# A change to a kernel

A Trainium2 kernel in Tile. Each change is traced through the code before it is run; then its result is given, and at the end why.

## The inputs

From the reference program:

~~~python
D_MODEL = 1024
BATCH = 1
SEQ = 2048
DEPTH = 1
DEC_BATCH = 1
DEC_SEQ = 64
PAST_LEN = 4096
CHUNK = 64
QBLK = 128
SB_HEADS = 8
SB_HEAD_DIM = 128
SB_WIDTH = SB_HEADS * SB_HEAD_DIM
POOL_WINDOWS = (2, 4, 8, 16)
POOL_GROUPS = len(POOL_WINDOWS)
POOL_WIDTH = D_MODEL
POOL_GROUP_DIM = POOL_WIDTH // POOL_GROUPS
POOL_BUF = max(POOL_WINDOWS) - 1
IN_COLS = 4 * SB_WIDTH + 2 * POOL_WIDTH + 2 * D_MODEL
EPS = 1e-6
kernel_name = "stickbreak_pool_gated_hybrid_step"
_drawn_inputs = setup_inputs
def setup_inputs(seed: int = 0) -> dict:
    key = jax.random.key(seed)
    ks = jax.random.split(key, 13)
    f = jnp.float32
    nrm = lambda k, s, sc: jax.random.normal(k, s, f) * sc
    return {
        "x_prompt": nrm(ks[0], (BATCH, SEQ, D_MODEL), 1.0),
        "x_sample": nrm(ks[1], (DEC_BATCH, DEC_SEQ, D_MODEL), 1.0),
        "cache_k": nrm(ks[2], (DEPTH, DEC_BATCH, PAST_LEN, SB_HEADS, SB_HEAD_DIM), 1.0),
        "cache_v": nrm(ks[3], (DEPTH, DEC_BATCH, PAST_LEN, SB_HEADS, SB_HEAD_DIM), 1.0),
        "state_pool": nrm(ks[4], (DEPTH, DEC_BATCH, POOL_BUF, POOL_WIDTH), 1.0),
        "norm_g": 1.0 + nrm(ks[5], (DEPTH, D_MODEL), 0.05),
        "w_in": nrm(ks[6], (DEPTH, D_MODEL, IN_COLS), D_MODEL ** -0.5),
        "w_pool": nrm(ks[7], (DEPTH, POOL_GROUPS, POOL_GROUP_DIM, POOL_GROUP_DIM), POOL_GROUP_DIM ** -0.5),
        "pool_scale": 1.0 + nrm(ks[8], (DEPTH, POOL_WIDTH), 0.1),
        "w_br_a": nrm(ks[9], (DEPTH, SB_WIDTH, D_MODEL), SB_WIDTH ** -0.5),
        "w_br_b": nrm(ks[10], (DEPTH, POOL_WIDTH, D_MODEL), POOL_WIDTH ** -0.5),
        "w_out": nrm(ks[11], (DEPTH, D_MODEL, D_MODEL), D_MODEL ** -0.5),
        "final_g": 1.0 + nrm(ks[12], (D_MODEL,), 0.05),
    }
def setup_inputs(seed=0):
    import zlib
    import numpy as np
    out = dict(_drawn_inputs(seed))
    spreads = {}
    factors = {'cache_k': 5.235}
    for name, (base, spread) in spreads.items():
        noise = np.random.default_rng([zlib.crc32(name.encode()), seed]).standard_normal(out[name].shape)
        drawn = base * np.exp(spread * noise) if base else spread * noise
        out[name] = __import__('jax').numpy.asarray(drawn.astype(out[name].dtype))
    for name, factor in factors.items():
        out[name] = (out[name] * factor).astype(out[name].dtype)
    return out
~~~

## The kernel

This version passes the check below. Parts that the changes do not touch are left out, as marked.

~~~python
from contextlib import ExitStack
import concourse.bass as bass
import concourse.tile as tile
from concourse import bass_utils, mybir
from concourse.masks import make_identity
from concourse._compat import with_exitstack
F32 = mybir.dt.float32
F32R = mybir.dt.float32r
AF = mybir.ActivationFunctionType
ALU = mybir.AluOpType
PSUM = bass.MemoryType.PSUM
DRAM = bass.MemoryType.DRAM
P = 128
D = 1024
KT = D // P
# ... lines 16 to 18 left out
DEC = 64
PAST = 4096
RA = SEQ // 2 + DEC
# ... lines 22 to 26 left out
SCALE = DH ** -0.5
NEG = -1e30
OFF_Q, OFF_K, OFF_V, OFF_GA, OFF_U, OFF_GB, OFF_M = (i * 1024 for i in range(7))
GROUPS_A = ((0, 512), (512, 256), (768, 320))
GROUPS_B = ((0, 512), (512, 512))
FINE_A = ((0, 256), (256, 256), (512, 256), (768, 320))
FINE_B = ((0, 256), (256, 256), (512, 256), (768, 256))
NR = 352
WFORMS = ("b11", "b21", "t2", "t1", "t3", "b22", "t4")
@with_exitstack
def kernel_body(
    ctx: ExitStack,
    tc: tile.TileContext,
    x_prompt, x_sample, cache_k, cache_v, state_pool, norm_g, w_in, w_pool,
    pool_scale, w_br_a, w_br_b, w_out, final_g,
# ... lines 42 to 47 stand in the diff
    kp, vp = k_prompt[0, 0], v_prompt[0, 0]
    ksm, vsm = k_sample[0, 0], v_sample[0, 0]
    win = w_in[0]
    dram = ctx.enter_context(tc.tile_pool(name="dram", bufs=1, space=DRAM))
    aT_d = dram.tile([D, R], F32, name="aT_d")
    bT_d = dram.tile([D, R], F32, name="bT_d")
    gb_d = dram.tile([D, R], F32, name="gb_d")
    sm_d = dram.tile([2 * D, R], F32, name="sm_d")
    mp_d = dram.tile([D, R], F32, name="mp_d")
    m_d = dram.tile([D, R], F32, name="m_d")
    tw_d = dram.tile([3, 4, D // 2, D // 2], F32, name="tw_d")
    const = ctx.enter_context(tc.tile_pool(name="const", bufs=1))
    ident = const.tile([P, P], F32, name="ident")
    make_identity(nc, ident)
    identr = const.tile([P, P], F32R, name="identr")
    rstd = const.tile([P, 17], F32, name="rstd")
    def split(hi, lo, src, eng=None):
        if eng == "v":
            nc.vector.tensor_copy(hi, src)
        else:
            nc.scalar.copy(hi, src)
        (nc.gpsimd if eng == "g" else nc.vector).tensor_tensor(lo, src, hi.bitcast(F32), op=ALU.subtract)
    def rsqrt_of_mean(out, ss, tmp):
        v = tmp[0]
        nc.vector.tensor_scalar(v, ss, 1.0 / D, EPS, op0=ALU.mult, op1=ALU.add)
        nc.scalar.activation(tmp[1], v, AF.Sqrt)
        nc.vector.reciprocal(out, tmp[1])
        nc.vector.tensor_tensor(tmp[1], out, out, op=ALU.mult)
        nc.vector.tensor_tensor(tmp[1], tmp[1], v, op=ALU.mult)
        nc.vector.tensor_scalar(tmp[1], tmp[1], -0.5, 1.5, op0=ALU.mult, op1=ALU.add)
        nc.vector.tensor_tensor(out, out, tmp[1], op=ALU.mult)
# ... lines 79 to 83 left out
    clock = [0.0]
    waiting = []
    def mm_ns(n):
        return max(107.0, n * 0.4167)
    def defer(delay, fn):
        waiting.append((clock[0] + delay, fn))
    def settle(final=False):
        for w in [w for w in waiting if final or w[0] <= clock[0]]:
            waiting.remove(w)
            clock[0] += w[1]() or 0.0
    def run(*gens):
        gens = [[g, t, 0.0] for g, t in gens if g is not None]
        while gens:
            g = min(gens, key=lambda x: x[2] / x[1])
            try:
                ns = next(g[0])
                g[2] += ns
                clock[0] += ns
            except StopIteration:
                gens.remove(g)
            settle()
    def chain(*gs):
        for g in gs:
            yield from g
    def take(gen, ns):
        t = 0.0
        while t < ns:
            try:
                d = next(gen)
            except StopIteration:
                return
            t += d
            yield d
    with ExitStack() as front:
        pool = front.enter_context(tc.tile_pool(name="front", bufs=1, side="left"))
        psum = front.enter_context(tc.tile_pool(name="fpsum", bufs=2, space=PSUM))
        sidex = ExitStack()
        side = sidex.enter_context(tc.tile_pool(name="side", bufs=1, side="right"))
        attx = ExitStack()
        attp = attx.enter_context(tc.tile_pool(name="attp", bufs=1, side="right"))
        def stage(name):
            return side.tile([P, 528], F32, name=name, tag="st", bufs=4)
        def outgoing(name):
            return pool.tile([P, 512], F32, name=name, tag="out", bufs=3)
        mask2 = side.tile([P, DEC], F32R, name="mask2")
        ident2 = side.tile([P, DEC], F32, name="ident2")
        pscale = side.tile([P, KT], F32, name="pscale")
        icnt = side.tile([P, 16], F32, name="icnt")
        hist = side.tile([P, KT, BUF], F32, name="hist")
        shist = side.tile([P, KT, BUF], F32, name="shist")
        ss = pool.tile([P, 17], F32, name="ss")
        sq = [pool.tile([P, 17], F32, name=f"sq{i}") for i in range(2)]
        nc.vector.memset(ss, 1.0)
        nc.scalar.activation(sq[0], ss, AF.Sqrt)
        hhi = pool.tile([P, KT, RA], F32R, name="hhi")
        hlo = pool.tile([P, KT, RA], F32R, name="hlo")
        def square_sum(c, b, m, xt):
            jk = attp.tile([P, 528], F32, name="jk", tag="be", bufs=8)
            acc = pool.tile([P, 1], F32, name="acc", tag="acc", bufs=4)
            nc.scalar.activation(jk[0:m, 0:512], xt[0:m, 0:512], AF.Square,
                                 accum_out=ss[0:m, c:c + 1] if b == 0 else acc[0:m])
            if b == 1:
                nc.vector.tensor_tensor(ss[0:m, c:c + 1], ss[0:m, c:c + 1], acc[0:m], op=ALU.add)
        def root(c0, n):
            rsqrt_of_mean(rstd[:, c0:c0 + n], ss[:, c0:c0 + n], [t[:, c0:c0 + n] for t in sq])
        def load_x(half, i, b, t):
# ... lines 150 to 205 stand in the diff
                    xt = stage("xs")
                    load_x(1, i, b, xt)
                    square_sum(9 + i, b, P, xt)
                yield 1.0
            root(9, 8)
        def build_h1(i0, i1):
            gain = norm_gain()
            for i in range(i0, i1):
                for b in range(2):
                    xt = attp.tile([P, 528], F32, name="xb", tag="be", bufs=8)
# ... lines 216 to 233 stand in the diff
                    for k in range(KT):
                        nc.tensor.matmul(ps[:, 0:n], whi[:, k], hhi[:, k, c0:c0 + n], start=k == 0, stop=False)
                        nc.tensor.matmul(ps[:, 0:n], whi[:, k], hlo[:, k, c0:c0 + n], start=False, stop=False)
                        nc.tensor.matmul(ps[:, 0:n], wlo[:, k], hhi[:, k, c0:c0 + n], start=False, stop=k == KT - 1)
                        if k == KT - 1:
                            evac(g, c0, n, ps)
                        if k % 2:
                            yield 6 * mm_ns(n)
        def groups_of(half):
            return GROUPS_A if half == 0 else GROUPS_B
        def slab_ns(half):
            return 24 * sum(mm_ns(n) for _, n in groups_of(half))
        def gate_evac(half, dst, row, silu):
            def evac(g, c0, n, ps):
                s = outgoing("sgm")
                nc.scalar.activation(s[:, 0:n], ps[:, 0:n], AF.Sigmoid)
                if silu:
                    nc.vector.tensor_tensor(s[:, 0:n], ps[:, 0:n], s[:, 0:n], op=ALU.mult)
                r0 = half * RA + c0
                nc.sync.dma_start(dst[row:row + P, r0:r0 + n], s[:, 0:n])
# ... lines 254 to 258 left out
        def pool_group(half, gi):
            w = WINDOWS[gi]
            groups = groups_of(half)
            parts, gates = {}, {}
            wraw = pool.tile([P, 2, 256], F32, name="wraw", tag="raw", bufs=3)
            nc.sync.dma_start(wraw, w_pool[0, gi].rearrange("(k p) c -> p k c", p=P))
            wphi = side.tile([P, 2, 256], F32R, name="wphi")
            wplo = side.tile([P, 2, 256], F32R, name="wplo")
            split(wphi, wplo, wraw)
            def pooled(hi, lo, t0, n, ext, start):
                cur, width = ext, 1
                while width < w:
                    nxt = side.tile([P, 528], F32, name=f"s{2 * width}")
                    c0 = BUF - w + 2 * width
                    nc.vector.tensor_tensor(nxt[:, c0:BUF + n], cur[:, c0:BUF + n],
                                            cur[:, c0 - width:BUF + n - width], op=ALU.add)
                    cur, width = nxt, width * 2
                b0 = w if start else 0
                if start:
                    nc.vector.tensor_tensor(cur[:, BUF:BUF + w], cur[:, BUF:BUF + w], icnt[:, 0:w], op=ALU.mult)
                    nc.vector.tensor_tensor(cur[:, BUF:BUF + w], cur[:, BUF:BUF + w], ext[:, BUF:BUF + w],
                                            op=ALU.subtract)
                res = cur[:, BUF + b0:BUF + n]
                nc.vector.scalar_tensor_tensor(res, res, 1.0 / w, ext[:, BUF + b0:BUF + n],
                                               op0=ALU.mult, op1=ALU.subtract)
                split(hi[:, t0:t0 + n], lo[:, t0:t0 + n], cur[:, BUF:BUF + n])
            def evac_u(s):
                c = gi * 2 + s
                def evac(g, c0, n, ps):
                    hi = side.tile([P, 512], F32R, name="phi", tag="qhi", bufs=3)
                    lo = side.tile([P, 512], F32R, name="plo", tag="qlo", bufs=3)
# ... lines 290 to 309 left out
                    if s == 1:
                        for t in range(2):
                            row, r0 = (gi * 2 + t) * P, half * RA + c0
# ... lines 313 to 317 left out
            def mapped(g, c0, n, s):
# ... lines 319 to 322 left out
                for k in range(2):
                    hi, lo = parts[k, g]
# ... lines 325 to 331 left out
                return 6 * mm_ns(n)
            yield from proj(groups, [(OFF_U + (gi * 2 + s) * P, evac_u(s)) for s in range(2)])
        def tail_out(c, src, dst):
            tr = psum.tile([P, 512], F32, name="tr")
            nc.tensor.transpose(tr[0:BUF, 0:P], src, ident)
            t = side.tile([P, P], F32, name="tl", tag="sgs", bufs=2)
            nc.scalar.copy(t[0:BUF], tr[0:BUF, 0:P])
            nc.sync.dma_start(dst[0, 0, :, c * P:(c + 1) * P], t[0:BUF])
            return 107.0
        def constants():
            nc.vector.tensor_copy(identr, ident)
            mtmp = side.tile([P, P], F32, name="mtmp", tag="sgs", bufs=2)
# ... lines 344 to 346 left out
            for src, dst in ((mtmp, mask2), (ident, ident2)):
                nc.vector.tensor_copy(dst[0:DEC], src[0:DEC, 0:DEC])
                nc.vector.tensor_copy(dst[DEC:P], src[DEC:P, DEC:P])
            for i in range(16):
                nc.gpsimd.memset(icnt[:, i:i + 1], 1.0 / (i + 1))
        def load_state():
            nc.sync.dma_start(pscale, pool_scale[0].rearrange("(c p) -> p c", p=P))
            sts = []
            for b in range(2):
                sts.append(stage("spool"))
                nc.sync.dma_start(sts[b][0:BUF, 0:512], state_pool[0, 0, :, b * 512:(b + 1) * 512])
            def turned():
                tr = psum.tile([P, 512], F32, name="tr")
                for c in range(KT):
                    nc.tensor.transpose(tr[:, c * 16:c * 16 + BUF], sts[c // 4][0:BUF, c % 4 * P:(c % 4 + 1) * P],
                                        ident[0:BUF, 0:BUF])
                nc.vector.tensor_copy(shist, tr[:, 0:P].rearrange("p (c b) -> p c b", c=KT)[:, :, 0:BUF])
# ... lines 364 to 371 left out
        def kchunk():
            return (attp.tile([P, 512], F32R, name="khi", tag="khi", bufs=4),
                    attp.tile([P, 512], F32R, name="klo", tag="klo", bufs=4))
        def vchunk():
            t = attp.tile([P, 2, 512], F32R, name="v", tag="v", bufs=4)
            return t[:, 0], t[:, 1]
        def natural(src, rows, dst):
            tr = psum.tile([P, 512], F32, name="tr")
            nt = (rows + P - 1) // P
            m = min(rows, P)
            for j in range(nt):
                nc.tensor.transpose(tr[0:m, j * P:(j + 1) * P], src[:, j * m:(j + 1) * m], ident)
            nat = outgoing("nat")
            nc.scalar.copy(nat[0:m, 0:nt * P], tr[0:m, 0:nt * P])
            for t in dst:
# ... lines 387 to 393 stand in the diff
            c0h = half * 2
            def staged(g, c0, n, ps):
                st = stage("kst")
                nc.scalar.copy(st[:, 0:n], ps[:, 0:n])
                return st, min(n, 1024 - c0), c0 // 512, c0 % 512
            def spill(kind, c, o, src):
                if half == 0:
                    if o == 0:
                        kvd[kind, hd, c] = dram.tile([P, 512], F32, name=f"{kind}d{hd}_{c}")
                    n = src.shape[-1]
                    nc.sync.dma_start(kvd[kind, hd, c][:, o:o + n], src)
            def evac_k(g, c0, n, ps):
                st, npr, c, o = staged(g, c0, n, ps)
                if o == 0:
                    out["k"][c0h + c] = kchunk()
                khi, klo = out["k"][c0h + c]
                split(khi[:, o:o + npr], klo[:, o:o + npr], st[:, 0:npr], "v")
                spill("k", c, o, st[:, 0:npr])
                if npr < n:
                    nc.sync.dma_start(sk_d[hd], st[:, npr:n])
                def rows():
                    r0 = half * 1024 + c0
                    natural(st[:, 0:npr], npr, [kp[r0:r0 + npr, hd, :]])
                    if npr < n:
                        natural(st[:, npr:n], DEC, [ksm[:, hd, :]])
                    return n * 0.85
                defer(6500 if fine else 2500, rows)
            def evac_v(g, c0, n, ps):
# ... lines 422 to 425 left out
                def rows():
                    r0 = half * 1024 + c0
                    nat = natural(st[:, 0:npr], npr, [vp[r0:r0 + npr, hd, :]])
                    split(vhi[:, o:o + npr], vlo[:, o:o + npr], nat[:, 0:npr], "v")
                    spill("v", c, o, nat[:, 0:npr])
                    if npr < n:
                        natural(st[:, npr:n], DEC, [vsm[:, hd, :], sv_d[hd]])
                    return n * 0.85
                defer(6500 if fine else 2500, rows)
            def evac_q(g, c0, n, ps):
                npr = min(n, 1024 - c0)
                blk, b0 = c0h + c0 // 512, c0 % 512
                if b0 == 0:
                    out["q"][blk] = (side.tile([P, 512], F32R, name="qhi", tag="qhi", bufs=3),
                                     side.tile([P, 512], F32R, name="qlo", tag="qlo", bufs=3))
                qhi, qlo = out["q"][blk]
                split(qhi[:, b0:b0 + npr], qlo[:, b0:b0 + npr], ps[:, 0:npr])
                if npr < n:
                    t = side.tile([P, P], F32, name="qsm", tag="sgs", bufs=2)
                    nc.scalar.copy(t[:, 0:DEC], ps[:, npr:n])
                    nc.sync.dma_start(sq_d[hd], t[:, 0:DEC])
            def evac_g(g, c0, n, ps):
                npr = min(n, 1024 - c0)
                blk, b0 = c0h + c0 // 512, c0 % 512
                if b0 == 0:
                    turn[0] += 1
                    out["g"][blk] = side.tile([P, 528], F32, name="sga", tag=f"s{2 << turn[0] % 4}")
                t = out["g"][blk][:, b0:b0 + npr]
                nc.scalar.activation(t, ps[:, 0:npr], AF.Sigmoid)
                nc.vector.tensor_tensor(t, ps[:, 0:npr], t, op=ALU.mult)
                if npr < n:
                    t = side.tile([P, P], F32, name="gsm", tag="sgs", bufs=2)
                    nc.scalar.activation(t[:, 0:DEC], ps[:, npr:n], AF.Sigmoid)
# ... lines 459 to 469 stand in the diff
            nc.gpsimd.affine_select(out=t, in_=t, compare_op=ALU.is_gt, fill=fill, base=0,
                                    pattern=[[-1, P]], channel_multiplier=1)
        def weights_of_block(z, off, carry, diag=False, be=None):
            if be is None:
                be = attp.tile([P, 528], F32, name="be", tag="be", bufs=8)
            om = attp.tile([P, 513], F32, name="om", tag="om", bufs=3)
            nc.scalar.activation(om[:, off:512], z[:, off:512], AF.Sigmoid, scale=-SCALE)
            nc.scalar.activation(be[:, off:512], z[:, off:512], AF.Sigmoid, scale=SCALE)
            if carry is None:
                nc.gpsimd.memset(om[:, 512:513], 1.0)
            else:
                nc.gpsimd.tensor_copy(om[:, 512:513], carry)
            if diag:
                strictly_causal(om[:, 384:512], 1.0)
                strictly_causal(be[:, 384:512], 0.0)
            rev = om[:, off:513][:, ::-1]
            nc.vector.tensor_tensor_scan(rev, rev, rev, 1.0, op0=ALU.mult, op1=ALU.bypass)
            nxt = attp.tile([P, 1], F32, name="carry", tag="carry", bufs=10)
            nc.gpsimd.tensor_copy(nxt, om[:, off:off + 1])
            nc.vector.tensor_tensor(be[:, off:512], be[:, off:512], om[:, off + 1:513], op=ALU.mult)
            return be, nxt
        def split_weights():
            t = attp.tile([P, 2, 512], F32R, name="a", tag="a", bufs=2)
            return t[:, 0], t[:, 1]
        class Stream:
            def __init__(self, half):
                self.half = half
                self.units = [(hd, qb, c, i) for hd in range(H) for qb in (2 * half + 1, 2 * half)
                              for c in range(qb, -1, -1) for i in range(4)]
                self.n = 0
                self.be = {}
                self.carry = {}
                self.split = {}
                self.att = {}
            def head_ns(self, hd):
                return sum(3 * mm_ns(P * (i + 1)) + (4 - i) * 109 + 3 * mm_ns(P * (4 - i)) if c == qb else 1732.0
                           for h_, qb, c, i in self.units if h_ == hd)
            def scores(self, n):
                hd, qb, c, i = self.units[n]
                out = heads[self.half, hd]
                diag = c == qb
                for cc in range(2 * self.half - 1, -1, -1):
                    if cc in out["k"]:
                        continue
                    for kind, chunk in (("k", kchunk), ("v", vchunk)):
                        raw = attp.tile([P, 512], F32, name=f"{kind}back", tag=f"{kind}raw", bufs=2)
                        nc.sync.dma_start(raw, kvd[kind, hd, cc])
                        out[kind][cc] = chunk()
                        split(*out[kind][cc], raw, "g")
                khi, klo = out["k"][c]
# ... lines 520 to 522 left out
                z = psum.tile([P, 512], F32, name="z")
# ... lines 524 to 530 left out
            def transposes(self, n):
                hd, qb, c, j = self.units[n]
                i0 = j if c == qb else 0
                tr = psum.tile([P, 512], F32, name="tr")
                for i in range(i0, 4):
                    be, off = self.be[hd, qb, c, i]
# ... lines 537 to 541 left out
            def products(self, n):
                hd, qb, c, j = self.units[n]
                vhi, vlo = heads[self.half, hd]["v"][c]
                ahi, alo = self.split.pop(n)
                first, last = c == qb and j == 0, c == 0 and j == 3
                if first:
                    self.acc = psum.tile([P, 512], F32, name="att")
# ... lines 549 to 571 left out
        def sample_stream():
# ... lines 573 to 576 left out
            def keys(n):
# ... lines 578 to 600 left out
                raws = []
                for e in range(2):
                    raw = attp.tile([P, 2, 2 * P], F32, name="kraw", bufs=2)
# ... lines 604 to 606 left out
                for hh in range(2):
                    tr = psum.tile([P, 512], F32, name="tr")
# ... lines 609 to 614 left out
            def scores(n):
# ... lines 616 to 622 left out
                be = attp.tile([P, 528], F32, name="be", tag="be", bufs=8)
                for hh in range(2):
                    khi, klo = ks[hh]
# ... lines 626 to 635 left out
                for e in range(1 if new else 2):
                    raw = attp.tile([P, 2, 2 * P], F32, name="vraw", bufs=2)
# ... lines 638 to 650 left out
            def transposes(n):
                hp, c = units[n]
                be, off, vs = st[n]
                m = DEC if c == NEW else P
                nt = (512 - off) // m
                tr = psum.tile([P, 512], F32, name="tr")
# ... lines 657 to 659 left out
                split(a[0:m, 0:nt, :, 0, :], a[0:m, 0:nt, :, 1, :],
                      tr[0:m, 0:nt * P].rearrange("p (j h q) -> p j h q", j=nt, h=2))
                st[n] = (a, vs, m, nt)
                return nt * 109.0
            def products(n):
                hp, c = units[n]
                a, vs, m, nt = st.pop(n)
                if c == NEW:
                    accs[0] = psum.tile([P, 512], F32, name="att")
# ... lines 669 to 675 left out
                if c == 0:
                    parts = []
                    for hh in range(2):
                        o = side.tile([P, P], F32, name="as", tag="sgs", bufs=2)
                        nc.scalar.copy(o, acc[:, hh * 256:hh * 256 + P])
                        nc.vector.tensor_tensor(o, acc[:, hh * 256 + P:(hh + 1) * 256], o, op=ALU.add)
                        parts.append(o)
                    def done():
                        tr = psum.tile([P, 512], F32, name="tr")
                        for hh in range(2):
                            nc.tensor.matmul(tr[:, hh * DEC:(hh + 1) * DEC], parts[hh], ident2, start=True, stop=True)
                        o2 = outgoing("as2")
                        nc.vector.tensor_tensor(o2[:, 0:P], tr[:, 0:P], gs[hp].rearrange("p h q -> p (h q)"),
                                                op=ALU.mult)
# ... lines 690 to 694 left out
                return nt * 2 * mm_ns(256)
            end = len(units)
            for n in range(-1, end + 2):
                if n + 1 < end:
                    yield from keys(n + 1)
                if 0 <= n < end:
                    yield scores(n)
                if 0 <= n - 1 < end:
                    yield transposes(n - 1)
                if 0 <= n - 2 < end:
                    yield products(n - 2)
        SAMPLE_NS = 32 * 3070.0 + 4 * 1500.0
        def heads_phase(half, first):
            att = Stream(half)
            pns = 4 * slab_ns(half)
            run((first, pns))
            for hd in range(H - 1):
                run((att.steps(hd), att.head_ns(hd)), (head_proj(half, hd + 1), pns),
                    (stats1(), 8.0) if half == 0 and hd == 2 else (None, 0))
                if half == 0 and hd == 2:
# ... lines 715 to 729 stand in the diff
        run((tail_att, tail_ns), (chain(*[proj(GROUPS_A, [branch_gate(0, c)]) for c in range(2)]), 2 * pns))
        rest = []
        for g in range(4):
            rest += [proj(GROUPS_A, [branch_gate(0, c)]) for c in (2 * g, 2 * g + 1) if c > 1]
            rest.append(proj(GROUPS_A, [merge_gate(0, 3 * g)]))
            rest.append(pool_group(0, g))
            rest += [proj(GROUPS_A, [merge_gate(0, 3 * g + i)]) for i in (1, 2)]
        rest += [proj(GROUPS_A, [merge_gate(0, c)]) for c in range(12, 2 * KT - 2)]
        run((sample_stream(), SAMPLE_NS), (chain(*rest), 28.0 * pns))
        fin = proj(GROUPS_A, [merge_gate(0, c) for c in (2 * KT - 2, 2 * KT - 1)])
        run((take(fin, 48 * mm_ns(512) - 1), 1.0))
        run((fin, 2 * 24 * (mm_ns(256) + mm_ns(320))), (build_h1(0, 4), 8 * 436.0))
        settle(True)
        first = head_proj(1, 0, True)
        run((take(first, 2 * fine_ns - 1), 2 * fine_ns), (build_h1(4, 8), 8 * 436.0))
        tail_att, tail_ns = heads_phase(1, first)
        pns = slab_ns(1)
        run((tail_att, tail_ns), (chain(*[proj(GROUPS_B, [branch_gate(1, c)]) for c in range(4)]), 4 * pns))
        rest = []
        for g in range(4):
            rest += [proj(GROUPS_B, [branch_gate(1, c)]) for c in (2 * g, 2 * g + 1) if c > 3]
            rest.append(pool_group(1, g))
        rest.append(proj(GROUPS_B, [merge_gate(1, 0)]))
        run((chain(*rest), 1.0))
# ... lines 754 to 756 left out
        wright = ctx.enter_context(tc.tile_pool(name="wright", bufs=1, side="right"))
        rform = ctx.enter_context(tc.tile_pool(name="rform", bufs=1, side="right"))
        wpool = {nm: wright for nm in WFORMS[:4]}
# ... lines 760 to 765 left out
        def weight_sums(i):
            for k in range(4):
                t = {}
                for nm, r, c in (("b11", 0, 0), ("b12", 0, 1), ("b22", 1, 1), ("b21", 1, 0)):
                    t[nm] = kept_tile("ws").rearrange("p a b -> p (a b)")[:, 0:512]
                    nc.gpsimd.dma_start(t[nm], weights[i][r * 512 + k * P:r * 512 + (k + 1) * P, c * 512:(c + 1) * 512])
                for j, out, x, y in differences(t):
                    nc.gpsimd.tensor_tensor(out, x, y, op=ALU.subtract)
                    nc.gpsimd.dma_start(tw_d[i, j, k * P:(k + 1) * P, :], out)
                yield 1.0
        def sums_step(i, k):
            t = {}
            for h in range(2):
                r = h * 512 + k * P
                raw = wright.tile([P, 2, 512], F32, name="wraw", bufs=2)
                nc.sync.dma_start(raw, weights[i][r:r + P, :].rearrange("p (j c) -> p j c", j=2))
                for j in range(2):
                    t[f"b{h + 1}{j + 1}"] = raw[:, j]
# ... lines 784 to 791 left out
        def form_half(i, nm, k, pin=False):
            if nm[0] == "t":
                src = tw_d[i, int(nm[1]) - 1]
            else:
                r, c = (int(x) - 1 for x in nm[1:])
                src = weights[i][r * 512:(r + 1) * 512, c * 512:(c + 1) * 512]
            raw = wright.tile([P, 2, 512], F32, name="wraw", bufs=2)
            pinned(nc.sync.dma_start(raw, src[k * P:(k + 2) * P].rearrange("(k p) c -> p k c", p=P)), pin)
            def halves():
                if k == 0:
                    wf[i, nm] = [wpool[nm].tile([P, 4, 512], F32R, name=f"{nm}{part}") for part in ("hi", "lo")]
                hi, lo = (t[:, k:k + 2] for t in wf[i, nm])
                pinned(nc.scalar.copy(hi, raw), pin)
                pinned(nc.vector.tensor_tensor(lo, raw, hi.bitcast(F32), op=ALU.subtract), pin)
            return halves
        def forms(i, nms, pin=False):
            todo = [(nm, k) for nm in nms for k in (0, 2)]
            ahead = [form_half(i, *h, pin) for h in todo[:2]]
            yield 1.0
            for n in range(len(todo)):
                ahead.pop(0)()
                if n + 2 < len(todo):
                    ahead.append(form_half(i, *todo[n + 2], pin))
                yield 1.0
        def row_form():
            return [rform.tile([P, 4, NR], F32R, name=nm, bufs=2) for nm in ("rhi", "rlo")]
        wf, rf = {}, {}
        def before_closing():
            yield from weight_sums(0)
            yield from weight_sums(1)
            for p in range(2):
                hi, lo = rf[p] = row_form()
                for k in (0, 2):
                    raw = wright.tile([P, 2, 512], F32, name="wraw", bufs=2)
                    src = aT_d[p * 512 + k * P:p * 512 + (k + 2) * P, 0:NR].rearrange("(k p) r -> p k r", p=P)
                    nc.sync.dma_start(raw[:, :, 0:NR], src)
                    split(hi[:, k:k + 2], lo[:, k:k + 2], raw[:, :, 0:NR])
                    yield 1.0
            yield from forms(0, ("b11", "b21", "t1", "t2"), True)
        run((chain(*[proj(GROUPS_B, [merge_gate(1, c)]) for c in range(1, 2 * KT)]), 15 * slab_ns(1)),
            (before_closing(), 21.0))
        settle(True)
    wleft = ctx.enter_context(tc.tile_pool(name="wleft", bufs=1, side="left"))
    wpool.update((nm, wleft) for nm in WFORMS[4:])
    def product(ps, stat, mov, first, cols, rows):
        for k in range(4):
            nc.tensor.matmul(ps, stat[0][:, k, cols], mov[0][:, k, rows], start=first and k == 0, stop=False,
                             skip_group_check=True)
            nc.tensor.matmul(ps, stat[0][:, k, cols], mov[1][:, k, rows], start=False, stop=False,
# ... lines 841 to 847 stand in the diff
        t = kept_tile(name)
        if len(ps.shape) == 2:
            t = t.rearrange("p a b -> p (a b)")[0:ps.shape[0], 0:ps.shape[1]]
        nc.scalar.copy(t, ps)
        return t
    pairs = [(half * RA + i * P, half * 1024 + i * P) for half in range(2) for i in range(0, 8, 2)]
    merged, of, s12, s34 = {}, {}, {}, {}
    def fetch(n, halves=(0, 1)):
        r0 = pairs[n][0]
        for h in halves:
            t = pool.tile([P, 4, 256], F32, name=("mt", "mb")[h], bufs=1 + h)
            merged.setdefault(n, {})[h] = t
            nc.sync.dma_start(t, m_d[h * 512:(h + 1) * 512, r0:r0 + 256].rearrange("(k p) r -> p k r", p=P))
    def residual(src, m):
        xt = pool.tile([P, D], F32, name="xo", bufs=4)
        nc.sync.dma_start(xt[0:m], src)
        return xt
# ... lines 865 to 870 left out
    def group(n, names, srcs):
        hi, lo = (t.rearrange("p a b -> p (a b)")[:, 0:len(names) * 512].rearrange("p (j k c) -> p j k c", k=4, c=P)
                  for t in row_form())
        for j, (nm, src) in enumerate(zip(names, srcs)):
            split(hi[:, j], lo[:, j], src)
            of[n, nm] = (hi[:, j], lo[:, j])
# ... lines 877 to 884 left out
    def out_sums(n, spare):
        r11, r12, r21, r22 = blocks(n)
        s12[n] = sum_tile("s1"), spare("s2")
        nc.vector.tensor_tensor(s12[n][0], r21, r22, op=ALU.add)
        nc.vector.tensor_tensor(s12[n][1], s12[n][0], r11, op=ALU.subtract)
    def out_his(n):
        t = [x.rearrange("p a b -> p (a b)")[:, 0:1024].rearrange("p (j k c) -> p j k c", k=4, c=P) for x in row_form()]
        for j, (nm, src) in enumerate(zip(("s2", "s1"), s12[n][::-1])):
            nc.scalar.copy(t[0][:, j], src)
            of[n, nm] = (t[0][:, j], t[1][:, j])
    def out_los(n):
        r11, r12, r21, r22 = blocks(n)
        s1, s2 = s12.pop(n)
        for nm, src in (("s2", s2), ("s1", s1)):
            nc.vector.tensor_tensor(of[n, nm][1], src, of[n, nm][0].bitcast(F32), op=ALU.subtract)
        s34[n] = [kept_block(nm) for nm in ("s3", "s4")]
        nc.vector.tensor_tensor(s34[n][0], r11, r21, op=ALU.subtract)
# ... lines 902 to 912 left out
    with tc.manual_schedule(engines={E.PE, E.DVE, E.Activation, E.SP}):
        gates = ctx.enter_context(tc.tile_pool(name="gates", bufs=1, side="left"))
        rowx = ExitStack()
        rowp = rowx.enter_context(tc.tile_pool(name="rowp", bufs=1, side="left"))
# ... lines 917 to 919 left out
        raws, sgs_, mps, x1, x2, x5, xs_, ys_ = {}, {}, {}, {}, {}, {}, {}, {}
        def load_rows(s, nm):
            i, t, _ = order[s]
            src = (aT_d, bT_d)[i]
            a, b = int(nm[1]) - 1, int(nm[2]) - 1
            raws[nm] = rowp.tile([P, 4, NR], F32, name=nm)
            r0 = (2 * t + a) * NR
            nc.sync.dma_start(raws[nm], src[b * 512:(b + 1) * 512, r0:r0 + NR].rearrange("(k p) r -> p k r", p=P))
        def sum3():
            raws["s3"] = rowp.tile([P, 4, NR], F32, name="s3")
# ... lines 930 to 954 left out
        def emit(src, other, hold=False):
# ... lines 956 to 959 left out
            if other is not None:
                nc.vector.tensor_tensor(other, src, other, op=ALU.add)
                src = other
# ... lines 963 to 973 left out
        for i, base, nms, at in ((0, 2, WFORMS[4:], [5, 6, 7, 8, 9, 10]),
                                 (1, 28, WFORMS, [30 + (8 * h) // 5 for h in range(14)]),
                                 (2, 70, WFORMS, [71 + h for h in range(10)] + [85, 86, 87, 88])):
# ... lines 977 to 991 left out
        for nm in ("r21", "r11", "r22"):
# ... lines 993 to 1054 left out
        g_bc = []
        done = []
        def norm_sums(i):
            xt, m, _ = done[i]
# ... lines 1059 to 1066 left out
        def norm_scale(n=2, m=P):
# ... lines 1068 to 1073 left out
            for i in range(n):
                xt, m, dst = done[i]
                for b in range(2):
                    bs = slice(b * 512, (b + 1) * 512)
# ... lines 1078 to 1089 left out
        def add_late():
            while late:
                xt, bs, other = late.pop(0)
# ... lines 1093 to 1096 left out
        for n, (_, r) in enumerate(pairs):
# ... lines 1098 to 1119 left out
            else:
                tail = [pool.tile([P, 4, 256], F32, name=nm, bufs=b) for nm, b in (("mt", 1), ("mb", 2))]
                for h in range(2):
                    src = m_d[h * 512:(h + 1) * 512, 1024:RA].rearrange("(k p) r -> p k r", p=P)
# ... lines 1124 to 1143 left out
            if last:
                both = row_form()
# ... lines 1146 to 1165 left out
        xt = xts[0]
        norm_sums(1)
        norm_root()
        for b, terms in enumerate((((0, "b11"), (1, "b21")), ((0, "b11"), (0, "t1"), (1, "b22")))):
            ps = accumulator("x")
            left_to_do = 4 * len(terms)
            for h, nm in terms:
                for k in range(4):
                    first = left_to_do == 4 * len(terms)
# ... lines 1175 to 1178 left out
            bs = slice(b * 512, (b + 1) * 512)
# ... lines 1180 to 1193 left out
def kernel(**inputs):
# ... lines 1195 to 1201 left out
    for name in _INS:
        a = _np.ascontiguousarray(inputs[name])
        arrays[f"in_{name}_dram"] = a
        args.append(nc.dram_tensor(f"in_{name}_dram", a.shape, _mybir.dt.from_np(a.dtype), kind="ExternalInput").ap())
    for i, (shape, dtype) in enumerate(_OUTS):
        dt = _mybir.dt.from_np(_np.dtype(dtype))
        args.append(nc.dram_tensor(f"out_{i}_dram", shape, dt, kind="ExternalOutput").ap())
    with _tile.TileContext(nc) as tc:
        with tc.manual_schedule(engines={_mybir.EngineType.PE}):
# ... lines 1211 to 1213 left out
~~~

## The check

Each version is built for the chip and then run in the instruction-level simulator with its race detector on. The run must end, and the outputs must be finite and agree with the reference within bounds. A version can fail by a data race, a semaphore race, a deadlock, NaN or inf, wrong values, a read of memory that it has not written, or a refusal by the build. The simulator fills memory that was never written with NaN and refuses most reads of bytes that still belong to an earlier tile. Tile gives a tile its slot at its first write; tiles of one tag take their slots in the order in which the code first writes them, while other ready work may be reordered; a deadlock over slots is found when the kernel is built.

## Change 1, to the kernel above

~~~diff
--- before.py
+++ after.py
@@ -42,6 +42,7 @@
     y_prompt, y_sample, k_prompt, v_prompt, pool_prompt, k_sample, v_sample, pool_sample,
 ):
     nc = tc.nc
+    E = mybir.EngineType
     xp, xs = x_prompt[0], x_sample[0]
     yp, ys = y_prompt[0], y_sample[0]
     ck, cv = cache_k[0, 0], cache_v[0, 0]
@@ -150,56 +151,59 @@
             src, m = row_tile(half, i)
             nc.sync.dma_start(t[0:m, 0:512], src[:, b * 512:(b + 1) * 512])
             return m
-        def norm_gain():
+        def gain_row():
+            ones = side.tile([P, P], F32, name="ones", tag="sgs", bufs=2)
+            nc.gpsimd.memset(ones[0:1], 1.0)
+            row = attp.tile([P, 2, 512], F32, name="g_row", tag="a", bufs=2)
+            nc.sync.dma_start(row[0:1], norm_g[0:1].rearrange("o (b c) -> o b c", b=2))
+            return ones, row
+        def norm_gain(row=None):
+            ones, row = row or gain_row()
             g = []
             for b in range(2):
-                g.append(attp.tile([P, 528], F32, name="g_bc", tag="be", bufs=8))
-                nc.sync.dma_start(g[b][:, 0:512], norm_g[0:1, b * 512:(b + 1) * 512].broadcast_to([P, 512]))
+                g.append(psum.tile([P, 512], F32, name="att"))
+                nc.tensor.matmul(g[b], ones[0:1], row[0:1, b], start=True, stop=True)
             return g
         def normalise(half, i, b, m, xt, gain):
             c = half * 9 + i
             x = xt[0:m, 0:512]
-            if b and c > 1:
-                nc.vector.tensor_scalar(x, x, rstd[0:m, c:c + 1], None, op0=ALU.mult)
-                nc.gpsimd.tensor_tensor(x, x, gain[b][0:m, 0:512], op=ALU.mult)
-            else:
-                nc.vector.scalar_tensor_tensor(x, x, rstd[0:m, c:c + 1], gain[b][0:m, 0:512],
-                                               op0=ALU.mult, op1=ALU.mult)
-        def transposed_h(i, b, m, xt):
-            tr = psum.tile([P, 512], F32, name="tr")
+            nc.vector.scalar_tensor_tensor(x, x, rstd[0:m, c:c + 1], gain[b][0:m, 0:512],
+                                           op0=ALU.mult, op1=ALU.mult)
+        def turned_h(m, xt, name="tr"):
+            tr = psum.tile([P, 512], F32, name=name)
             trv = tr.rearrange("p (j r) -> p j r", j=4)
             for j in range(4):
                 nc.tensor.transpose(trv[:, j, 0:m], xt[0:m, j * P:(j + 1) * P], ident[0:m, 0:m])
-            split(hhi[:, b * 4:b * 4 + 4, i * P:i * P + m], hlo[:, b * 4:b * 4 + 4, i * P:i * P + m],
-                  trv[:, :, 0:m])
+            return trv[:, :, 0:m]
+        def block_h(t, i, b, m):
+            return t[:, b * 4:b * 4 + 4, i * P:i * P + m]
+        def transposed_h(i, b, m, xt):
+            split(block_h(hhi, i, b, m), block_h(hlo, i, b, m), turned_h(m, xt))
             return 436.0
         x0 = {}
         gain0 = []
-        def prepare_x0(i0, i1):
-            for i in range(i0, i1):
-                m = DEC if i == 8 else P
-                if 4 <= i < 8:
-                    both = attp.tile([P, 2, 512], F32, name="xt2", tag="v", bufs=4)
-                for b in range(2):
-                    if i < 4:
-                        xt = attp.tile([P, 512], F32, name="xt", tag=("khi", "klo")[b], bufs=4)
-                    elif i < 8:
-                        xt = both[:, b]
-                    else:
-                        xt = stage("xt")
-                    load_x(0, i, b, xt)
-                    square_sum(i, b, m, xt)
-                    x0[i, b] = xt
-            if not gain0:
-                gain0.extend(norm_gain())
-            root(i0, i1 - i0)
-            for i in range(i0, i1):
-                for b in range(2):
-                    normalise(0, i, b, DEC if i == 8 else P, x0[i, b], gain0)
-        def build_h0(i0, i1):
-            for i in range(i0, i1):
-                for b in range(2):
-                    yield transposed_h(i, b, DEC if i == 8 else P, x0[i, b])
+        def rows0(i):
+            return DEC if i == 8 else P
+        def fetch_x0(i, bs=(0, 1)):
+            for b in bs:
+                if i < 4:
+                    xt = attp.tile([P, 512], F32, name="xt", tag=("khi", "klo")[b], bufs=4)
+                elif i < 6:
+                    xt = attp.tile([P, 512], F32, name="xt", tag=("kraw", "vraw")[b], bufs=2)
+                elif i < 8:
+                    if b == 0:
+                        x0[i] = attp.tile([P, 2, 512], F32, name="xt2", tag="v", bufs=4)
+                    xt = x0[i][:, b]
+                else:
+                    xt = stage("xt")
+                load_x(0, i, b, xt)
+                x0[i, b] = xt
+        def squares_x0(i):
+            for b in range(2):
+                square_sum(i, b, rows0(i), x0[i, b])
+        def normalise_x0(i):
+            for b in range(2):
+                normalise(0, i, b, rows0(i), x0[i, b], gain0)
         def stats1():
             for i in range(8):
                 for b in range(2):
@@ -216,18 +220,24 @@
                     load_x(1, i, b, xt)
                     normalise(1, i, b, P, xt, gain)
                     yield transposed_h(i, b, P, xt)
-        def load_w(src, kts, width, eng=None):
-            whi = pool.tile([P, kts, width], F32R, name="whi", tag="whi", bufs=2)
-            wlo = pool.tile([P, kts, width], F32R, name="wlo", tag="wlo", bufs=2)
-            sv = src.rearrange("(k p) c -> p k c", p=P)
-            step = 512 // width
-            for k in range(0, kts, step):
-                raw = pool.tile([P, step, width], F32, name="raw", tag="raw", bufs=3)
-                nc.sync.dma_start(raw, sv[:, k:k + step, :])
-                split(whi[:, k:k + step], wlo[:, k:k + step], raw, eng)
+        def raw_w(col, k, spare=False):
+            if spare:
+                raw = attp.tile([P, 513], F32, name="raws", tag="om", bufs=3)[:, 0:512].rearrange("p (k c) -> p k c", k=4)
+            else:
+                raw = pool.tile([P, 4, P], F32, name="raw", tag="raw", bufs=3)
+            nc.sync.dma_start(raw, win[:, col:col + P].rearrange("(k p) c -> p k c", p=P)[:, k:k + 4, :])
+            return raw
+        def form_w(spare=False):
+            if spare:
+                return [attp.tile([P, KT, P], F32R, name=nm, tag="a", bufs=2) for nm in ("wqhi", "wqlo")]
+            return [pool.tile([P, KT, P], F32R, name=nm, tag=nm, bufs=2) for nm in ("whi", "wlo")]
+        def load_w(col, eng=None, spare=False):
+            whi, wlo = form_w(spare)
+            for k in range(0, KT, 4):
+                split(whi[:, k:k + 4], wlo[:, k:k + 4], raw_w(col, k), eng)
             return whi, wlo
-        def proj(groups, slabs, eng=None):
-            ws = [load_w(win[:, col:col + P], KT, P, eng) for col, _ in slabs]
+        def proj(groups, slabs, eng=None, ws=()):
+            ws = list(ws) + [load_w(col, eng, n == 2) for n, (col, _) in enumerate(slabs) if n >= len(ws)]
             for g, (c0, n) in enumerate(groups):
                 for (whi, wlo), (_, evac) in zip(ws, slabs):
                     ps = psum.tile([P, 512], F32, name="pj")
@@ -387,7 +397,7 @@
                 nc.sync.dma_start(t.rearrange("(j p) d -> p j d", p=m),
                                     nat[0:m, 0:nt * P].rearrange("p (j d) -> p j d", d=P))
             return nat
-        def head_proj(half, hd, fine=False):
+        def head_proj(half, hd, fine=False, ws=()):
             groups = groups_of(half)
             col = hd * P
             out = {"k": {}, "v": {}, "q": {}, "g": {}}
@@ -459,11 +469,12 @@
                     nc.vector.tensor_tensor(t[:, 0:DEC], ps[:, npr:n], t[:, 0:DEC], op=ALU.mult)
                     nc.sync.dma_start(sg_d[hd], t[:, 0:DEC])
             if fine:
-                yield from proj(FINE_B if half else FINE_A, [(OFF_K + col, evac_k), (OFF_V + col, evac_v)], "g")
+                yield from proj(FINE_B if half else FINE_A,
+                                [(OFF_K + col, evac_k), (OFF_V + col, evac_v), (OFF_Q + col, evac_q)], "g", ws)
             else:
                 yield from proj(groups, [(OFF_K + col, evac_k)])
                 yield from proj(groups, [(OFF_V + col, evac_v)])
-            yield from proj(groups, [(OFF_Q + col, evac_q)])
+                yield from proj(groups, [(OFF_Q + col, evac_q)])
             yield from proj(groups, [(OFF_GA + col, evac_g)])
             heads[half, hd] = out
         def strictly_causal(t, fill):
@@ -715,15 +726,82 @@
                     load_state()
             settle(True)
             return chain(att.steps(H - 1), att.steps(None)), att.head_ns(H - 1) + 6000.0
-        fine_ns = 2 * 24 * mm_ns(256)
-        first = head_proj(0, 0, True)
-        prepare_x0(0, 2)
-        run((build_h0(0, 2), 1.0))
-        run((take(first, 1.0), 1.0))
-        for i0, i1 in ((2, 4), (4, 6), (6, 9)):
-            prepare_x0(i0, i1)
-        for i0, i1 in ((2, 4), (4, 6), (6, 9)):
-            run((take(first, fine_ns - 1000), fine_ns), (build_h0(i0, i1), 4 * 436.0))
+        fine_ns = 3 * 24 * mm_ns(256)
+        with tc.manual_schedule(engines={E.Activation, E.DVE, E.SP}):
+            ws = [form_w(), form_w(), form_w(True)]
+            raws = {}
+            def raw0(n, k):
+                raws[n, k] = raw_w((OFF_K, OFF_V, OFF_Q)[n], k, 2 * n + k // 4 > 2)
+            def split0(n, k):
+                split(*(t[:, k:k + 4] for t in ws[n]), raws.pop((n, k)), "g")
+            fetch_x0(0, (0,))
+            row = gain_row()
+            fetch_x0(0, (1,))
+            fetch_x0(1)
+            for n, k in ((0, 0), (0, 4), (1, 0)):
+                raw0(n, k)
+            for i in (2, 3):
+                fetch_x0(i)
+            for n, k in ((1, 4), (2, 0), (2, 4)):
+                raw0(n, k)
+            for i in range(4, 9):
+                fetch_x0(i)
+            gain0.extend(norm_gain(row))
+            def turns(i, name="tr"):
+                return [turned_h(rows0(i), x0[i, b], name) for b in range(2)]
+            def hi(i, b, tr):
+                nc.scalar.copy(block_h(hhi, i, b, rows0(i)), tr)
+            def lo(i, b, tr):
+                nc.vector.tensor_tensor(block_h(hlo, i, b, rows0(i)), tr, block_h(hhi, i, b, rows0(i)).bitcast(F32),
+                                        op=ALU.subtract)
+            def turn_x0(i, name="tr"):
+                for b, tr in enumerate(turns(i, name)):
+                    hi(i, b, tr)
+                    lo(i, b, tr)
+                clock[0] += 872.0
+            for i in range(2):
+                squares_x0(i)
+                root(i, 1)
+                if i == 0:
+                    normalise_x0(0)
+            normalise_x0(1)
+            tr = [turns(0)]
+            for b in range(2):
+                hi(0, b, tr[0][b])
+            for k in (0, 4):
+                split0(0, k)
+            tr.append(turns(1, "z"))
+            for b in range(2):
+                hi(1, b, tr[1][b])
+            for b in range(2):
+                for i in range(2):
+                    lo(i, b, tr[i][b])
+            for k in (0, 4):
+                split0(1, k)
+            first = head_proj(0, 0, True, ws)
+            def go(n):
+                run((take(first, n * 6 * mm_ns(256) - 1.0), 1.0))
+            for g, tiles in enumerate(((2, 3), (4, 5), (6, 7, 8))):
+                squares_x0(tiles[0])
+                go(3)
+                root(tiles[0], 1)
+                go(1)
+                if g == 0:
+                    for k in (0, 4):
+                        split0(2, k)
+                normalise_x0(tiles[0])
+                for i in tiles[1:]:
+                    squares_x0(i)
+                root(tiles[1], len(tiles) - 1)
+                go(4)
+                for i in tiles[1:]:
+                    normalise_x0(i)
+                go(2)
+                turn_x0(tiles[0])
+                go(2)
+                for i in tiles[1:]:
+                    turn_x0(i)
+            run((take(first, 72 * mm_ns(320) - 1.0), 1.0))
         constants()
         tail_att, tail_ns = heads_phase(0, first)
         pns = slab_ns(0)
@@ -841,7 +919,6 @@
                              skip_group_check=True)
             nc.tensor.matmul(ps, stat[1][:, k, cols], mov[0][:, k, rows], start=False, stop=k == 3,
                              skip_group_check=True)
-    E = mybir.EngineType
     bpsum = ctx.enter_context(tc.tile_pool(name="bpsum", bufs=2, space=PSUM))
     ahead = {}
     def kept(ps, name):
~~~

### Trace

1. The hunks in order.
 - `E` moves from before `bpsum` to the top of the body.
 - `gain_row` and `norm_gain` are new: `ones` (side, tag `sgs`), `g_row` (attp, tag `a`, bufs=2), and two PSUM tiles `att` written by matmuls. They replace broadcast DMAs into tag `be`.
 - `normalise` becomes one DVE instruction that reads the gain from PSUM. `turned_h` and `block_h` split up `transposed_h`. `fetch_x0` uses tags `khi`, `klo`, `kraw`, `vraw`, `v` and `st`.
 - `raw_w`, `form_w` and `load_w` gain a spare form: raw tiles in tag `om` (3 slots), weights `wqhi`/`wqlo` in tag `a` (2 slots). `proj` takes ready weights `ws`, and gives slab n == 2 the spare form.
 - `head_proj` with `fine` now projects K, V and Q together.
 - The opening is rewritten under a manual schedule for Activation, DVE and SP, and `fine_ns` goes from 2 to 3 slabs.

2. `E` is assigned before every printed use, including the old one in `tc.manual_schedule(engines={E.PE, ...})`. This closes.

3. Gain matmul operands. `ones[0:1]` is [1,128] F32 and `row[0:1, b]` is [1,512] F32, so the output is [128,512] F32, 2048 bytes, exactly one PSUM bank. Both operands start at partition 0. The Trainium skill's PSUM page limits a matmul output to one bank, and this meets it. `ones[0:1]` is memset first, and row 0 of `g_row` is loaded in full (2 × 512). No unwritten byte is read here.

4. `normalise` on DVE: `x` is in SBUF, `rstd` is a pointer scalar in SBUF, and `gain[b]` is the only tensor in PSUM. The skill's PSUM page allows one PSUM tensor input per VectorE instruction. The old GpSimd branch that multiplied by `gain` is gone, which matters because GpSimd cannot reach PSUM. Legal.

5. `split(..., "g")` puts the subtraction on GpSimd with `src` a raw tile in SBUF. In the opening, `lo` for h reads `tr` (PSUM) through `nc.vector`. Is there a fine-path call that sends PSUM to GpSimd? `evac_q` calls `split(qhi..., ps...)` without `eng`, so DVE takes it. Closed.

6. Tag `a` in the opening. `form_w(True)` is called before `gain_row`, but slots go at first write. First writes in code order: `g_row` (DMA), then `wqhi` and `wqlo` in `split0(2, 0)` during g == 0. `g_row` takes slot 0 and is read last by the gain matmuls, issued at `gain0.extend(norm_gain(row))`, ahead of every projection matmul. `wqhi` takes slot 1; `wqlo` takes slot 0 once those matmuls are done. Nothing in that wait comes after `wqlo` in program order. Closed for half 0.

7. Other tags in the opening. The raws number six: `2 * n + k // 4 > 2` is false for (0,0), (0,4), (1,0), which use the three `raw` slots, and true for (1,4), (2,0), (2,4), which use the three `om` slots. `khi` and `klo` hold x0 tiles 0 to 3 in 4 slots each. The first `kchunk` waits for tile 0, whose transposes precede the projection. `v` holds tiles 6 and 7, leaving two slots for the two V chunks. `kraw` and `vraw` hold tiles 4 and 5 in two slots each. All fit.

8. Half 1 uses the same routines with `ws=()`. The lines are `first = head_proj(1, 0, True)` and then `run((take(first, 2 * fine_ns - 1), 2 * fine_ns), (build_h1(4, 8), 8 * 436.0))`. Which generator runs first? `run` picks `min(gens, key=lambda x: x[2] / x[1])`; both keys are 0.0, and `min` returns the earlier entry, `take(first, ...)`.

9. First trip: `proj` evaluates `load_w(col, eng, n == 2)` for n = 0, 1, 2, because `len(ws)` is 0. Slabs 0 and 1 take both slots of `whi` and both of `wlo`. Slab 2 calls `form_w(True)`, and its splits write `wqhi`, then `wqlo`: [128, 8, 128] F32R, 4096 bytes per partition, both in tag `a`. With bufs=2, both slots of `a` are now held. Then K matmuls for k = 0, 1 are issued and 6 × 107 = 642 ns are yielded.

10. Second trip: the keys are 642/15408 and 0, so `build_h1(4, 8)` starts. Its unchanged first line is `gain = norm_gain()`. With `row=None` that calls `gain_row()`, which makes a third tile of tag `a`, `g_row`, and writes it by DMA. It needs a slot held by `wqhi` or `wqlo`.

11. When do those slots come free? Their readers are the Q slab's matmuls in every group of `FINE_B`: `(0, 256), (256, 256), (512, 256), (768, 256)`. `take` alone stops near 2 × 7704 ns, after about two groups; the last two groups are generated later, inside `heads_phase(1, first)`. So the last reader of `wqhi` and of `wqlo` is a matmul in the group at 768, far behind this point in code order.

12. Could PE reach that matmul before the gain matmul? The kernel is traced under `tc.manual_schedule(engines={_mybir.EngineType.PE})`, so PE keeps code order. The gain matmul `nc.tensor.matmul(g[b], ones[0:1], row[0:1, b], ...)` precedes all Q matmuls of this projection and waits for the `g_row` DMA.

13. Data give the same cycle without PE order. The group at 512 reads `hhi[:, k, 512:768]`, which `transposed_h` for i = 4 and 5 must refill from tiles normalised with this gain. So `g_row` waits for slot `a`, the slot waits for the Q matmuls of groups 512 and 768, and those wait for the gain from `g_row`.

14. Could `g_row` take its slot ahead of `wqlo`? Tiles of one tag are first written in code order, and both weight tiles are written in the first trip. The earlier `build_h1(0, 4)` has its own `g_row`, finished before, and cannot lend this one its bytes. The cycle stands.

15. Weighing: the opening closes at each tag checked, and operands are legal. The cycle in tag `a` at the start of half 1 depends on no timing, since the tie in `run` is fixed by list order. The forecast is a deadlock over slots, found while building.

Verdict before the run: it deadlocks (chance of passing: 4 in 100).

### Result

The version deadlocked.

~~~text
DeadlockException: Deadlock detected!
Tile kback_14695 (needed by I-14696, InstDMACopy from kernel.py::527) is waiting for a slot of tag 'kraw' of pool 'attp' (bufs=2); all of that tag's slots are held by kback_13714, kback_13725.
Tile vback_14701 (needed by I-14702, InstDMACopy from kernel.py::527) is waiting for a slot of tag 'vraw' of pool 'attp' (bufs=2); all of that tag's slots are held by vback_13720, vback_13731.
Tile g_row_13171 (needed by I-13172, InstDMACopy from kernel.py::158) is waiting for a slot of tag 'a' of pool 'attp' (bufs=2); all of that tag's slots are held by wqhi_13152, wqlo_13153.
Tile whi_13634 (needed by I-13638, InstTensorCopy from kernel.py::69) is waiting for a slot of tag 'whi' (without tag= or offset=, a tile's tag is its name) of pool 'front' (bufs=2); all of that tag's slots are held by whi_13132, whi_13142.
Tile raw_13759 (needed by I-13760, InstDMACopy from kernel.py::228) is waiting for a slot of tag 'raw' (without tag= or offset=, a tile's tag is its name) of pool 'front' (bufs=3); all of that tag's slots are held by raw_13636, raw_13640, raw_13755.
If the tiles on a line above must be live at the same time, raise bufs= for their tag or give some of them another tag.
  line 1286, in kernel: with _tile.TileContext(nc) as tc:
~~~

## Trying a fix

Steps 9 to 14 found it: g_row_13171, the row of `build_h1(4, 8)`, waits for tag `a` (bufs=2), held by wqhi_13152 and wqlo_13153. The row needs a slot outside the Q weights' lifetime; `v` has equal-sized slots and no later-group holder.

~~~diff
--- before.py
+++ after.py
@@ -155,5 +155,5 @@
             ones = side.tile([P, P], F32, name="ones", tag="sgs", bufs=2)
             nc.gpsimd.memset(ones[0:1], 1.0)
-            row = attp.tile([P, 2, 512], F32, name="g_row", tag="a", bufs=2)
+            row = attp.tile([P, 2, 512], F32, name="g_row", tag="v", bufs=4)
             nc.sync.dma_start(row[0:1], norm_g[0:1].rearrange("o (b c) -> o b c", b=2))
             return ones, row
~~~

In half 1 the row competes only with chunks 2 and 3 of head 0, then frees its slot after two gain matmuls, before the two chunks read back need it. In the opening, `v` holds the row, tiles 6 and 7 and one V chunk; the second V chunk reuses the row's slot. The size, 4096 bytes per partition, is unchanged. The main risk is a left-out holder of `v` or a fault hidden behind the deadlock; a pass is likely. Chance of passing: 85 in 100.

The patched version passed the check.

The run confirms that moving `g_row` to `v` cures the fault for the check; the patched version was not run on a chip. It keeps the whole change and gives up one `v` slot briefly, in the opening too. "No later-group holder" is false: V chunks outlive later groups, but the row is written first. Listing `build_h1(4, 8)` ahead of `take` in `run` is another place, untested.

## Why change 1 failed

The rule comes from the code and the build's answer: a slot is free only when its tile's last reader is done, so at least one holder must have no reader that depends on the tile that waits. Before the change the gain lay in tag `be`, bufs=8, and Q weights took `whi` and `wlo` in a projection of their own, so neither used tag `a`.

On a chip. The build stops while the instructions are being ordered, so no program exists and nothing reaches a chip.

The trace in hindsight. The forecast was right, by the right cause. Steps 9 to 13 decided it, and they hold against the message. Step 1 is wrong to call `norm_gain` new: it stood in the kernel before, and the change rewrites its body; the forecast does not rest on that.

Recounted: 642 ns is 6 × 107; 15408 is 2 × 7704, with `fine_ns` 3 × 24 × 107; the `wqhi` tile is 8 × 128 × 4 = 4096 bytes.

The result settles the doubt of step 14: `g_row` did not get its slot first. Step 6, that the opening's own use of tag `a` closes, agrees with a message that names only the later row. The patched version passes once the tile of `gain_row` alone changes its tag, in all of its calls, so for the check no fault that the patch leaves in place was hidden behind this deadlock.

To carry over. When a change puts long-lived weights into a tag that a helper also uses, follow every later call of that helper, not only the one in the rewritten opening, and ask whether at least one of the tag's holders can finish without the helper's result.
